# A change to a kernel

A Trainium2 kernel in raw Bass. Each change is traced through the code before it is run; then its result is given, and at the end why.

## The inputs

From the reference program:

~~~python
D_MODEL = 1024
BATCH = 1
SEQ = 256
DEPTH = 2
HEAD_DIM = 64
RMS_EPS = 1e-6
Q_BLOCK = 128
SPARSE_Q_BLOCK = 64
MLA_HEADS = 8
MLA_NOPE = 64
MLA_ROPE = 32
MLA_QK = MLA_NOPE + MLA_ROPE
MLA_V = 64
MLA_Q_RANK = 768
MLA_KV_RANK = 256
ROPE_THETA = 10000.0
MOBA_HEADS = 4
MOBA_BLOCK = 256
MOBA_TOPK = 3
DSA_HEADS = 4
IDX_HEADS = 16
IDX_DIM = 32
DSA_TOPK = 256
D_FF = -(-8 * D_MODEL // (3 * 256)) * 256
IN_WIDTHS = (MLA_Q_RANK, MLA_KV_RANK, MLA_ROPE,
             3 * MOBA_HEADS * HEAD_DIM, 3 * DSA_HEADS * HEAD_DIM,
             IDX_HEADS * IDX_DIM, IDX_DIM, IDX_HEADS, 3 * D_MODEL)
N_IN = sum(IN_WIDTHS)
kernel_name = "hybrid_mla_moba_dsa_gated_block"
_drawn_inputs = setup_inputs
def setup_inputs(seed: int = 0) -> dict:
    key = jax.random.key(seed)
    ks = iter(jax.random.split(key, 32))
    L, D = DEPTH, D_MODEL
    def w(shape, fan_in):
        return jax.random.normal(next(ks), shape, jnp.float32) * fan_in ** -0.5
    def gain(n):
        return 1.0 + 0.02 * jax.random.normal(next(ks), (L, n), jnp.float32)
    return {
        "x": jax.random.normal(next(ks), (BATCH, SEQ, D), jnp.float32),
        "c": jax.random.normal(next(ks), (BATCH, D), jnp.float32),
        "w_ada": w((L, D, 6 * D), D),
        "b_ada": 0.02 * jax.random.normal(next(ks), (L, 6 * D), jnp.float32),
        "norm1": gain(D),
        "w_in": w((L, D, N_IN), D),
        "g_cq": gain(MLA_Q_RANK),
        "w_uq": w((L, MLA_Q_RANK, MLA_HEADS * MLA_QK), MLA_Q_RANK),
        "g_ckv": gain(MLA_KV_RANK),
        "w_ukv": w((L, MLA_KV_RANK, MLA_HEADS * (MLA_NOPE + MLA_V)), MLA_KV_RANK),
        "qn_mla": gain(MLA_QK),
        "kn_mla": gain(MLA_QK),
        "qn_moba": gain(HEAD_DIM),
        "kn_moba": gain(HEAD_DIM),
        "qn_dsa": gain(HEAD_DIM),
        "kn_dsa": gain(HEAD_DIM),
        "w_br_a": w((L, MLA_HEADS * MLA_V, D), MLA_HEADS * MLA_V),
        "w_br_b": w((L, MOBA_HEADS * HEAD_DIM, D), MOBA_HEADS * HEAD_DIM),
        "w_br_c": w((L, DSA_HEADS * HEAD_DIM, D), DSA_HEADS * HEAD_DIM),
        "w_out": w((L, D, D), D),
        "norm2": gain(D),
        "w_gu": w((L, D, 2 * D_FF), D),
        "w_down": w((L, D_FF, D), D_FF),
    }
def setup_inputs(seed=0):
    import zlib
    import numpy as np
    out = dict(_drawn_inputs(seed))
    spreads = {}
    factors = {'g_cq': 8.0,
     'g_ckv': 7.176,
     'qn_mla': 8.0,
     'kn_mla': 8.0,
     'qn_moba': 8.0,
     'kn_moba': 7.447,
     'qn_dsa': 8.0,
     'kn_dsa': 8.0}
    for name, (base, spread) in spreads.items():
        noise = np.random.default_rng([zlib.crc32(name.encode()), seed]).standard_normal(out[name].shape)
        drawn = base * np.exp(spread * noise) if base else spread * noise
        out[name] = __import__('jax').numpy.asarray(drawn.astype(out[name].dtype))
    for name, factor in factors.items():
        out[name] = (out[name] * factor).astype(out[name].dtype)
    return out
~~~

## The kernel

This version passes the check below. Parts that the changes do not touch are left out, as marked.

~~~python
from contextlib import ExitStack
import numpy as np
import concourse.bass as bass
from concourse import mybir
F32 = mybir.dt.float32
F32R = mybir.dt.float32r
ALU = mybir.AluOpType
ACT = mybir.ActivationFunctionType
AX_X = mybir.AxisListType.X
P = 128
D = 1024
T = 256
DEPTH = 2
KT = D // P
TT = T // P
HD = 64
EPS = 1e-6
ROPE_THETA = 10000.0
A_HEADS, A_NOPE, A_ROPE, A_QK, A_V = 8, 64, 32, 96, 64
Q_RANK, KV_RANK = 768, 256
B_HEADS = C_HEADS = 4
IDX_HEADS, IDX_DIM = 16, 32
N_KEEP = min(256, T // 4)
D_FF = -(-8 * D // (3 * 256)) * 256
# ... lines 25 to 31 left out
C_G = C_IW + IDX_HEADS
C_BV = C_B + 2 * B_HEADS * HD
C_CV = C_C + 2 * C_HEADS * HD
RING = 3
SLAB = 2048
PA, PB = 2048, C_G - 2048
CB = PB // 3
FG = D_FF // 256
S_A = 0
S_B = S_A + KT
# ... lines 42 to 46 left out
S_OUT = S_BR + 4
S_FF = S_OUT + 4
S_DOWN0 = S_FF + 4
S_PAIR = S_DOWN0 + 1
NS = S_PAIR + 3 * (FG - 2) + 1
# ... lines 52 to 57 left out
SH1, SC1, G1, SH2, SC2, G2 = (KT * j for j in range(6))
ADA = [(SH1 + c, SC1 + c) for c in range(KT)] + [(G1 + c, G1 + c + 1) for c in range(0, KT, 2)] \
# ... lines 60 to 71 stand in the diff
K_COS = K_ND + P + T
K_SIN = K_COS + TT * A_ROPE
K_FAC = K_SIN + TT * A_ROPE
K_ALL = K_FAC + 2 * TT * 2 * B_HEADS
# ... lines 76 to 82 left out
        at = tok * P
# ... lines 84 to 98 left out
        self.sem, self.per_layer = sem, per_layer
    def at(self, l, n):
        return l * self.per_layer + n
class Chain:
    def __init__(self, eng, event):
        self.eng, self.event, self.n = eng, event, 0
# ... lines 105 to 120 left out
HEADS = [("b", h) for h in range(B_HEADS)] + [("a", h) for h in range(A_HEADS)] + [("c", h) for h in range(C_HEADS)]
NH = len(HEADS)
# ... lines 123 to 128 left out
NORM_BANKS = ((6, 7), (2, 3))
def build(nc, x, c, ada, slabs, vec, gain_rows, const, out):
    with ExitStack() as ctx:
        def sb(name, shape, dt=F32):
            return ctx.enter_context(nc.sbuf_tensor(name, shape, dt))
        def event(name, per_layer):
            return Event(ctx.enter_context(nc.semaphore(name)), per_layer)
        raw = sb("raw", [P, RING, SLAB])
        w_hi = sb("w_hi", [P, RING, SLAB], F32R)
        w_lo = sb("w_lo", [P, RING, SLAB], F32R)
        x_t = sb("x_t", [P, KT, T])
        h_hi = sb("h_hi", [P, KT, T], F32R)
        h_lo = sb("h_lo", [P, KT, T], F32R)
        proj = sb("proj", [P, TT, C_G])
# ... lines 143 to 145 left out
        kz_t = sb("kz_t", [P, 8, T])
        acc = sb("acc", [P, 3072])
        ikz = sb("ikz", [P, 4, T])
        score = sb("score", [P, P + T])
        sel_nd = sb("sel_nd", [P, P + T])
        konst = sb("konst", [P, K_ALL])
        gains = sb("gains", [P, N_GAIN])
        cols = sb("cols", [P, DEPTH, ROWS])
        mod = sb("mod", [P, DEPTH, 48])
        coef = sb("coef", [P, DEPTH, 16])
        cond = sb("cond", [P, D])
        ones = sb("ones", [P, 2])
        rstd = sb("rstd", [P, T])
        small = sb("small", [P, 64])
        eps = small[:, 0:1]
# ... lines 161 to 168 left out
        std_t = small[:, 8:10]
# ... lines 170 to 175 left out
        front_w = front[:, :, :].rearrange("p a b -> p (a b)")
# ... lines 177 to 192 left out
        glu_hi = [yh[:, 512 * i:512 * (i + 1)] for i in range(2)]
# ... lines 194 to 202 stand in the diff
        def gate(g):
            if g < 6:
                at = [C_IQ, 1024, C_C][g // 2]
# ... lines 206 to 216 stand in the diff
        raw_in = [event(f"raw_in{i}", 0) for i in range(RING)]
        gains_in = event("gains_in", 16)
# ... lines 219 to 235 stand in the diff
        pb_done = event("pb_done", 5)
# ... lines 237 to 239 left out
        ik_tp = event("ik_tp", 1)
        iqt_done = event("iqt_done", 2)
        ikz_done = event("ikz_done", 4)
# ... lines 243 to 269 left out
        scored = event("scored", NH)
# ... lines 271 to 276 left out
        pv_done = event("pv_done", NH)
# ... lines 278 to 296 left out
        def _(sp):
            def load(l, s):
                n = l * NS + s
                if n >= RING:
                    sp.wait_ge(lo_ready.sem, n - RING + 1)
                w = slab_words(s)
                sp.dma_start(raw[:, n % RING, 0:w], slabs[l, s, :, 0:w]).then_inc(raw_in[n % RING].sem, 16)
            def load_ada_pro(k):
# ... lines 305 to 311 stand in the diff
            load(0, 1)
            load_ada_pro(2)
            load(0, 2)
# ... lines 315 to 320 stand in the diff
                        if l:
                            sp.wait_ge(mqk_done.sem, mqk_done.at(l - 1, 2))
                        sp.dma_start(gains[:], gain_rows[l].partition_broadcast(P)).then_inc(gains_in.sem, 16)
                    load(l, s)
            for k in range(0, KT, 2):
                sp.wait_ge(x_done.sem, x_done.at(DEPTH - 1, 8 + k + 2))
                sp.dma_start(out[:, k * T:(k + 2) * T], x_t[:, k:k + 2, :].rearrange("p a t -> p (a t)"))\
                    .then_inc(out_stored.sem, 16)
# ... lines 329 to 355 stand in the diff
            def passes(b_out, st_hi, st_lo, mv_hi, mv_lo, start, stop):
                nc.tensor.matmul(b_out, st_hi, mv_hi, start=start, stop=False, skip_group_check=True)
# ... lines 358 to 364 left out
            def channel_slab(slot, tiles, first, final):
# ... lines 366 to 378 stand in the diff
                    last = nc.tensor.transpose(bank[NORM_BANKS[which][1]][:, t * P:(t + 1) * P], rs_rep[:, t, :], ident)
                last.then_inc(rs_tp.sem, 1)
            def gate_slab(l, g, tiles=(0, 1)):
                s = gate_slab_no(g)
                slot = slab(l, s)
# ... lines 384 to 390 left out
            def token_slab(l, s, n_k, k0, width, n_chunk, cw, b0, first, final):
                slot = slab(l, s)
                for t in range(TT):
                    for ch in range(n_chunk):
                        for kk in range(n_k):
# ... lines 396 to 401 left out
                            last = nc.tensor.matmul(o, a_hi, w_lo[:, slot, at:at + cw], start=False,
                                                    stop=(final and kk == n_k - 1))
# ... lines 404 to 414 stand in the diff
                        hh, hl = h_hi[:, k, t * P:(t + 1) * P], h_lo[:, k, t * P:(t + 1) * P]
# ... lines 416 to 422 stand in the diff
                                last.then_inc(pa_done.sem, 1)
                    last.then_inc(slab_used.sem, 1)
                for k in range(KT):
                    slot = slab(l, S_B + k)
                    for t in range(TT):
                        hh, hl = h_hi[:, k, t * P:(t + 1) * P], h_lo[:, k, t * P:(t + 1) * P]
                        for cc in range(3):
                            if k == 0:
                                pe.wait_ge(chunk_out.sem, chunk_out.at(l, 3 * t + cc + 1))
                            wh, wl = w_hi[:, slot, CB * cc:CB * (cc + 1)], w_lo[:, slot, CB * cc:CB * (cc + 1)]
# ... lines 433 to 549 left out
                for hf in range(2):
# ... lines 551 to 560 left out
                    slot = slab(l, s)
                    branch(slot, banks[0], 0, 0, 4).then_inc(slab_used.sem, 1)
                    slot = slab(l, s + 1)
# ... lines 564 to 568 left out
                for o in range(4):
# ... lines 570 to 573 left out
                    slot = slab(l, S_OUT + o)
                    hi, lo = [h_hi[:, 4 * kh + k, :] for k in range(4)], [h_lo[:, 4 * kh + k, :] for k in range(4)]
                    for m in range(4):
                        last = channel_tile(slot, bank[(6, 0)[ch] + m // 2][:, (m % 2) * T:(m % 2 + 1) * T], m * P,
                                            [512 * k for k in range(4)], hi, lo, m % 2 == 0, kh == 0, kh == 1)
                        if m == 3:
                            last.then_inc(slab_used.sem, 1)
                        elif kh and m == 1:
                            last.then_inc(xo_done.sem, 1)
# ... lines 583 to 592 stand in the diff
                    pe.wait_ge(glu_done.sem, glu_done.at(l, i - 1))
                    for kg in range(2):
                        slot = slab(l, gu_slab(i, kg))
                        hi, lo = [h_hi[:, 4 * kg + k, :] for k in range(4)], [h_lo[:, 4 * kg + k, :] for k in range(4)]
                        channel_slab(slot, [(bank[4 + 2 * par + e][:, m * T:(m + 1) * T], 256 * e + m * P,
                                             [512 * k for k in range(4)], hi, lo, m == 0)
                                            for e in range(2) for m in range(2)],
                                     kg == 0, kg == 1).then_inc(slab_used.sem, 1)
                def gate_up_tiles(slot, k, i):
                    for e in range(2):
                        for m in range(2):
                            col = 1024 * (k % 2) + 512 * i + 256 * e + m * P
# ... lines 605 to 608 left out
                def down(i):
                    par = i % 2
                    slot = slab(l, down_slab(i))
# ... lines 612 to 614 left out
                    for m in range(KT):
                        last = channel_tile(slot, bank[m // 2][:, (m % 2) * T:(m % 2 + 1) * T], m * P, [0, D], hi, lo,
                                            m % 2 == 0, i == 0, i == FG - 1)
# ... lines 618 to 625 stand in the diff
                    for k in (2 * q, 2 * q + 1):
                        pe.wait_ge(hlo_done.sem, hlo_done.at(l, KT + k + 1))
                        gate_up_tiles(slot, k, 0)
                        last = gate_up_tiles(slot, k, 1)
                    last.then_inc(slab_used.sem, 1)
                slots = [slab(l, S_FF + 2), slab(l, S_FF + 3)]
                for i in range(2):
                    for k in range(4, KT):
# ... lines 634 to 636 left out
                        if i == 1 and k % 2:
                            last.then_inc(slab_used.sem, 1)
# ... lines 639 to 641 left out
                for i in range(2, FG):
                    gate_up(i)
# ... lines 644 to 659 stand in the diff
            def hi(l, s):
                n, w = l * NS + s, slab_words(s)
                act.wait_ge(raw_in[n % RING].sem, 16 * (n // RING + 1))
                if n >= RING:
# ... lines 664 to 691 stand in the diff
                nc.scalar.activation(gate(g), bank[gate_bank(g)][:, :], ACT.Tanh, scale=0.5).then_inc(gate_out.sem, 1)
            def pass_a_out(l, n):
                if n < 7:
                    act.wait_ge(pa_done.sem, pa_done.at(l, n + 1))
                else:
                    act.wait_ge(slab_used.sem, slab_used.at(l, S_A + KT))
                at = PB + 512 * (n % 4)
                nc.scalar.activation(proj[:, n // 4, at:at + 512], bank[n][:, :], ACT.Copy).then_inc(chunk_out.sem, 1)
            def pass_b_out(l, n):
                if n < 5:
                    act.wait_ge(pb_done.sem, pb_done.at(l, n + 1))
                else:
                    act.wait_ge(slab_used.sem, slab_used.at(l, S_B + KT))
                at = CB * (n % 3)
# ... lines 706 to 722 stand in the diff
                hi(l, S_B + 1)
# ... lines 724 to 729 left out
                for j in range(2):
                    nc.scalar.activation(iq_t[:, 2 * j:2 * j + 2, :].rearrange("p a t -> p (a t)"), bank[6 + j][:, :],
                                         ACT.Copy).then_inc(iqt_done.sem, 1)
# ... lines 733 to 737 left out
                for n in range(6):
# ... lines 739 to 744 stand in the diff
                            act.wait_ge(cq_ss.sem, cq_ss.at(l, t + 1))
# ... lines 746 to 749 left out
                for k in range(KT):
                    nc.scalar.activation(y_hi[:, k, :], bank[k // 2][:, (k % 2) * T:(k % 2 + 1) * T], ACT.Copy,
                                         scale=cols[:, l, R_GQ + k:R_GQ + k + 1]).then_inc(cq_hi.sem, 1)
# ... lines 753 to 759 left out
                for m, n in ((0, Q_RANK), (1, KV_RANK)):
                    nc.scalar.activation(ssc[:, 2 * m:2 * m + 2], ssc[:, 2 * m:2 * m + 2], ACT.Sqrt, bias=eps,
                                         scale=1.0 / n).then_inc(cq_std.sem, 1)
# ... lines 763 to 773 left out
                for t in range(TT):
                    for ch in range(2):
                        at = t * Q_RANK + 384 * ch
                        nc.scalar.activation(q_a[:, at:at + 384], bank[2 * t + ch][:, 0:384], ACT.Copy,
                                             scale=ssc[:, t:t + 1]).then_inc(uq_out.sem, 1)
# ... lines 779 to 822 left out
                def expo(n):
# ... lines 824 to 826 left out
                    for t, (c0, c1) in enumerate(((0, P), (P, P + T))):
                        nc.scalar.activation(p_sb[n % 4][:, c0:c1], p_sb[n % 4][:, c0:c1], ACT.Exp,
                                             bias=negmax[n % 2][:, t:t + 1], scale=slope,
# ... lines 830 to 847 left out
                for hf in range(2):
                    for m in range(2):
                        hi(l, S_BR + 2 + 2 * hf + m)
                    for q in range(2):
                        act.wait_ge(m_done.sem, m_done.at(l, 2 * hf + q + 1))
                        k = 4 * hf + 2 * q
                        nc.scalar.activation(h_hi[:, k:k + 2, :].rearrange("p a t -> p (a t)"),
                                             merged(hf)[:, 512 * q:512 * (q + 1)], ACT.Copy, scale=0.5)\
# ... lines 856 to 866 stand in the diff
                    if i == 0:
                        act.wait_ge(gu_first.sem, gu_first.at(l, 1))
                    else:
                        act.wait_ge(slab_used.sem, slab_used.at(l, (S_FF + 3 if i == 1 else gu_slab(i, 1)) + 1))
                    nc.scalar.activation(silu_g[par], bank[4 + 2 * par][:, :], ACT.Silu).then_inc(silu_done.sem, 1)
                    act.wait_ge(glu_done.sem, glu_done.at(l, i + 1))
                    nc.scalar.activation(glu_hi[par], glu[par], ACT.Copy).then_inc(glu_hi_done.sem, 1)
# ... lines 874 to 886 left out
                hi(l, down_slab(FG - 1))
# ... lines 888 to 899 stand in the diff
                nc.vector.tensor_tensor(w_lo[:, n % RING, 0:w], raw[:, n % RING, 0:w], w_hi[:, n % RING, 0:w],
                                        ALU.subtract).then_inc(lo_ready.sem, 1)
            def ada_sum(place, l, tile):
                for e, col in enumerate(ADA[tile]):
                    w = place[:, D * e:D * (e + 1)]
                    ins = nc.vector.tensor_tensor_reduce(w, w, cond[:], 1.0, cols[:, l, col:col + 1], ALU.mult, ALU.add,
                                                         mod[:, l, col:col + 1])
                ins.then_inc(ada_used.sem, 1)
            state = {"ada": 0}
# ... lines 909 to 916 stand in the diff
                at, row = (SC2, R_N2) if which else (SC1, R_N1)
# ... lines 918 to 920 left out
            def norm_rs(l, which):
# ... lines 922 to 968 stand in the diff
                                          proj[:, t, C_IK:C_IK + IDX_DIM].unsqueeze(1).to_broadcast([P, 4, IDX_DIM]))\
                        .then_inc(ikrep_done.sem, 1)
# ... lines 971 to 982 stand in the diff
                    nc.vector.tensor_copy(ikz[q, r, :], bank[6][q, 0:T]).then_inc(ikz_done.sem, 1)
# ... lines 984 to 989 stand in the diff
                    nc.vector.scalar_tensor_tensor(out=y_lo[:, k, :], in0=bank[k // 2][:, (k % 2) * T:(k % 2 + 1) * T],
# ... lines 991 to 996 stand in the diff
                        .then_inc(pss_done.sem, 1)
                pair_sums(0, ss16)
# ... lines 999 to 1004 stand in the diff
                sin = konst[:, K_SIN:K_SIN + TT * A_ROPE].rearrange("p (t d) -> p t d", t=TT)
# ... lines 1006 to 1011 left out
                link(nc.vector.tensor_tensor(krw[:, :, half:], kr[:, :, 0:half], sin[:, :, half:], ALU.mult))
# ... lines 1013 to 1018 stand in the diff
                    v = proj[:, :, base:base + 512].rearrange("p t (g d) -> p t g d", d=HD)
# ... lines 1020 to 1135 left out
                for n in range(NH + 5):
# ... lines 1137 to 1140 left out
                    if 5 <= n < NH + 4 and n % 2:
                        pair = (n - 5) // 2
                        dve.wait_ge(y_hi_done.sem, y_hi_done.at(l, pair + 1))
                        nc.vector.tensor_tensor(y_lo[:, PAIR_Y[pair], :], bank[2 + pair % 2][:, 0:T],
                                                y_hi[:, PAIR_Y[pair], :], ALU.subtract).then_inc(y_lo_done.sem, 1)
# ... lines 1146 to 1148 left out
                        if step < 16:
                            top_keys(step // 8, 1)
# ... lines 1151 to 1162 stand in the diff
                                                       scalar=1.0, in1=bank[banks[0] + q][:, :], op0=ALU.add,
                                                       op1=ALU.mult).then_inc(m_first.sem, 1)
                    dve.wait_ge(m_first.sem, m_first.at(l, 2 * hf + 2))
                    dve.wait_ge(slab_used.sem, slab_used.at(l, S_BR + 2 * hf + 2))
                    for q in range(2):
# ... lines 1168 to 1176 left out
                        nc.vector.tensor_tensor(m_, m_, dst[2], ALU.add).then_inc(m_done.sem, 1)
                    for q in range(2):
                        k = 4 * hf + 2 * q
                        dve.wait_ge(m_hi.sem, m_hi.at(l, 2 * hf + q + 1))
                        nc.vector.scalar_tensor_tensor(out=h_lo[:, k:k + 2, :].rearrange("p a t -> p (a t)"),
                                                       in0=merged(hf)[:, 512 * q:512 * (q + 1)], scalar=0.5,
                                                       in1=h_hi[:, k:k + 2, :].rearrange("p a t -> p (a t)"),
# ... lines 1184 to 1191 stand in the diff
                    if k == 4:
                        lo(l, S_FF + 1)
                    if k % 4 == 0:
                        dve.wait_ge(xo_done.sem, xo_done.at(l, k // 4 + 1))
                    elif k % 4 == 2:
                        dve.wait_ge(slab_used.sem, slab_used.at(l, S_OUT + 3 + k // 4))
# ... lines 1198 to 1203 left out
                def glu_step(i):
# ... lines 1205 to 1208 left out
                    dve.wait_ge(glu_hi_done.sem, glu_hi_done.at(l, i + 1))
                    nc.vector.tensor_tensor(glu_lo[par], glu[par], glu_hi[par], ALU.subtract)\
# ... lines 1211 to 1217 stand in the diff
                lo(l, S_FF + 3)
# ... lines 1219 to 1232 left out
                    ada_step(i)
# ... lines 1234 to 1242 stand in the diff
                        dve.wait_ge(slab_used.sem, slab_used.at(l, NS))
                    nc.vector.scalar_tensor_tensor(out=x_t[:, k, :], in0=bank[k // 2][:, (k % 2) * T:(k % 2 + 1) * T],
                                                   scalar=mod[:, l, G2 + k:G2 + k + 1], in1=x_t[:, k, :], op0=ALU.mult,
                                                   op1=ALU.add).then_inc(x_done.sem, 1)
# ... lines 1247 to 1284 left out
        for e, col in enumerate(cols):
# ... lines 1286 to 1309 left out
~~~

## The check

Each version is built for the chip and then run in the instruction-level simulator with its race detector on. The run must end, and the outputs must be finite and agree with the reference within bounds. A version can fail by a data race, a semaphore race, a deadlock, NaN or inf, wrong values, a read of memory that it has not written, or a refusal by the build. The simulator fills memory that was never written with NaN and refuses most reads of bytes that still belong to an earlier tile. The race detector takes semaphore waits and drains, with what follows from them, as order. Queue order serves between TensorE's matmuls and transposes, except in the row-tile case below; on another engine it does not order a compute instruction's write after an earlier compute instruction's read, whatever the distance. It also counts as data races, when nothing orders them, two engines on one PSUM bank and 32-partition quadrant, reads included; two matmuls from different row tiles of one tiling mode into one bank and quadrant; and two Pool instructions in which different Q7 cores both read or both write the same 16 partitions, the cores being counted from each operand's start partition. A wait on an engine's compute instruction covers its earlier compute instructions. Most reads of SBUF or PSUM bytes last written under another tensor's name are refused, padding included.

## Change 1, to the kernel above

~~~diff
--- before.py
+++ after.py
@@ -60,12 +60,12 @@
     + [(SH2 + c, SC2 + c) for c in range(KT)] + [(G2 + c, G2 + c + 1) for c in range(0, KT, 2)]
 A_P, A_B, A_W, A_F = 0, 8, 12, 20
 N_ADA = len(ADA)
-ADA_B = [(0, A_B + i) for i in range(4)]
-ADA_W = [(0, A_W + i) for i in range(8)]
-ADA_F = [(0, A_F + i) for i in range(4)] + [(1, A_P + i) for i in range(8)] + [(1, A_W + i) for i in range(8)]
-ADA_B1 = [(1, A_B + i) for i in range(4)]
-ADA_F1 = [(1, A_F + i) for i in range(4)]
-ADA_SEQ = ADA_B + ADA_W + ADA_F + ADA_B1 + ADA_F1
+ADA_SEQ = []
+for _l in range(DEPTH):
+    _tiles = [(_l, A_B + i) for i in range(12)]
+    ADA_SEQ += [(*_tiles[i], i % 3) for i in range(6)] + [(*_tiles[i], i % 2) for i in range(6, 12)]
+    _tiles = [(_l, A_F + i) for i in range(4)] + ([(_l + 1, A_P + i) for i in range(8)] if _l + 1 < DEPTH else [])
+    ADA_SEQ += [(*t, i % 3) for i, t in enumerate(_tiles)]
 K_ID = 0
 K_CM = K_ID + P
 K_ND = K_CM + P + T
@@ -194,9 +194,11 @@
         glu_lo = [yl[:, 512 * i:512 * (i + 1)] for i in range(2)]
         ada_pro = [front_w[:, 2048 * i:2048 * (i + 1)] for i in range(4)] \
             + [acc[:, 0:2048], proj[:, 0, 0:2048], proj[:, 1, 0:2048]]
-        ada_raw = [front_w[:, 2048 * i:2048 * (i + 1)] for i in range(2)]
-        norm_sq = [proj[:, 0, 2048 + T * i:2048 + T * (i + 1)] for i in range(4)]
+        ada_raw = [front_w[:, 2048 * i:2048 * (i + 1)] for i in range(2)] + [acc[:, 0:2048]]
+        norm_sq = [proj[:, i // 2, 2048 + 2 * T * (i % 2):2048 + 2 * T * (i % 2 + 1)] for i in range(4)]
         norm_x = [proj[:, 1, 2048 + T * i:2048 + T * (i + 1)] for i in range(4)]
+        norm_h = [proj[:, 0, 2048 + T * i:2048 + T * (i + 1)] for i in range(4)]
+        ones_row = sel_nd[0:1, T:T + P]
         rs_rep = sel_nd[:, 0:T].rearrange("p (t m) -> p t m", t=TT)
         def merged(hf):
             return proj[:, hf, 0:1024]
@@ -206,11 +208,13 @@
                 return proj[:, g % 2, at:at + 512]
             return own[:, (g - 6) * 512:(g - 5) * 512]
         bank = [ctx.enter_context(nc.psum_tensor(f"bank{i}", [P, 512], F32)) for i in range(8)]
-        x_in = event("x_in", 0)
+        x_in = [event(f"x_in{m}", 0) for m in range(2)]
         konst_in = event("konst_in", 0)
         vec_in = event("vec_in", 0)
         cond_in = event("cond_in", 0)
+        cond_row = event("cond_row", 0)
         cond_ok = event("cond_ok", 0)
+        ident_in = event("ident_in", 0)
         ones_ok = event("ones_ok", 0)
         zeros_ok = event("zeros_ok", 0)
         apro_in = [event(f"apro_in{i}", 0) for i in range(KT)]
@@ -219,17 +223,19 @@
         hi_ready = event("hi_ready", NS)
         lo_ready = event("lo_ready", NS)
         slab_used = event("slab_used", NS)
-        ada_in = [event(f"ada_in{i}", 0) for i in range(2)]
+        ada_in = [event(f"ada_in{i}", 0) for i in range(3)]
         ada_used = event("ada_used", 0)
         coef_done = event("coef_done", 2)
         x_done = event("x_done", 16)
-        sq_done = event("sq_done", 16)
-        ss_done = event("ss_done", 16)
+        sqv_done = event("sqv_done", 0)
+        sq_done = event("sq_done", 8)
+        ss_done = event("ss_done", 2)
         std_done = event("std_done", 2)
         rs_done = event("rs_done", 2)
         rs_tp = event("rs_tp", 2)
         rstd_done = event("rstd_done", 2)
-        hn_done = event("hn_done", 16)
+        xr_done = event("xr_done", 8)
+        hs_done = event("hs_done", 16)
         hhi_done = event("hhi_done", 16)
         hlo_done = event("hlo_done", 16)
         pa_done = event("pa_done", 7)
@@ -305,7 +311,10 @@
                 if k == 7:
                     sp.wait_ge(coef_done.sem, 1)
                 sp.dma_start(ada_pro[k % 7], ada[0, A_P + k]).then_inc(apro_in[k].sem, 16)
-            sp.dma_start(x_t[:, :, :].rearrange("p a t -> p (a t)"), x).then_inc(x_in.sem, 16)
+            sp.dma_start(cond[0:1, :], c.unsqueeze(0)).then_inc(cond_in.sem, 16)
+            for m in range(2):
+                sp.dma_start(x_t[:, 4 * m:4 * m + 4, :].rearrange("p a t -> p (a t)"),
+                             x[:, 4 * T * m:4 * T * (m + 1)]).then_inc(x_in[m].sem, 16)
             load_ada_pro(0)
             load(0, 0)
             load_ada_pro(1)
@@ -315,6 +324,7 @@
             for k in range(3, KT):
                 load_ada_pro(k)
                 load(0, k)
+            sp.dma_start(konst[:, P:], const[:, P:]).then_inc(konst_in.sem, 16)
             for l in range(DEPTH):
                 for s in range(KT if l == 0 else 0, NS):
                     if s == S_B:
@@ -329,27 +339,42 @@
             sp.wait_ge(out_stored.sem, 16 * KT // 2)
         @block.gpsimd
         def _(pool):
+            nc.gpsimd.memset(eps, EPS).then_inc(zeros_ok.sem, 1)
+            nc.gpsimd.memset(ones_row, 1.0).then_inc(ones_ok.sem, 1)
             nc.gpsimd.memset(ones[:], 1.0).then_inc(ones_ok.sem, 1)
-            nc.gpsimd.memset(eps, EPS).then_inc(zeros_ok.sem, 1)
             nc.gpsimd.memset(kz_t[:], 0.0).then_inc(zeros_ok.sem, 1)
             nc.gpsimd.memset(ikz[:], 0.0).then_inc(zeros_ok.sem, 1)
             def load_ada(n):
-                pool.wait_ge(ada_used.sem, KT + n - 1 if n > 1 else KT)
-                l, tile = ADA_SEQ[n]
-                pool.dma_start(ada_raw[n % 2], ada[l, tile]).then_inc(ada_in[n % 2].sem, 16)
+                l, tile, place = ADA_SEQ[n]
+                before = [i for i in range(n) if ADA_SEQ[i][2] == place]
+                pool.wait_ge(ada_used.sem, KT + (before[-1] + 1 if before else 0))
+                pool.dma_start(ada_raw[place], ada[l, tile]).then_inc(ada_in[place].sem, 16)
             n = 0
             for l in range(DEPTH):
-                for _ in range(4):
+                for _ in range(10):
                     load_ada(n)
                     n += 1
-                pool.wait_ge(scored.sem, scored.at(l, NH))
-                for _ in range(len(ADA_W) + len(ADA_F) if l == 0 else len(ADA_F1)):
+                pool.wait_ge(scored.sem, scored.at(l, B_HEADS + A_HEADS))
+                for _ in range(2):
+                    load_ada(n)
+                    n += 1
+                pool.wait_ge(pv_done.sem, pv_done.at(l, NH))
+                for _ in range(12 if l + 1 < DEPTH else 4):
                     load_ada(n)
                     n += 1
         @block.tensor
         def _(pe):
             pe.wait_ge(ones_ok.sem, 1)
-            pe.wait_ge(konst_in.sem, 16)
+            pe.wait_ge(cond_in.sem, 16)
+            for m in range(2):
+                last = nc.tensor.matmul(bank[m][:, :], ones_row, cond[0:1, 512 * m:512 * (m + 1)], start=True, stop=True)
+            last.then_inc(cond_row.sem, 1)
+            def busy(n):
+                for _ in range(n):
+                    nc.tensor.matmul(bank[2][:, 0:T], kz_t[:, 0, 0:P], kz_t[:, 0, :], start=True, stop=True)
+            pe.wait_ge(zeros_ok.sem, 2)
+            busy(5)
+            pe.wait_ge(ones_ok.sem, 2)
             def slab(l, s):
                 pe.wait_ge(lo_ready.sem, lo_ready.at(l, s + 1))
                 return (l * NS + s) % RING
@@ -366,13 +391,20 @@
                 for o, col, offs, act_hi, act_lo, opens in tiles:
                     last = channel_tile(slot, o, col, offs, act_hi, act_lo, opens, first, final)
                 return last
-            def norm_sum(l, which, k):
-                pe.wait_ge(sq_done.sem, sq_done.at(l, 8 * which + k + 1))
+            def norm_sum(l, which, p):
+                if l == 0 and which == 0 and p < 2:
+                    pe.wait_ge(sqv_done.sem, p + 1)
+                else:
+                    pe.wait_ge(sq_done.sem, sq_done.at(l, 4 * which + p - 1))
                 b = bank[NORM_BANKS[which][0]]
-                for t in range(TT):
-                    last = nc.tensor.matmul(b[:, t:t + 1], norm_sq[k % 4][:, t * P:(t + 1) * P], ones[:, 0:1],
-                                            start=(k == 0 and t == 0), stop=(k == KT - 1), skip_group_check=True)
-                last.then_inc(ss_done.sem, 1)
+                for kk in range(2):
+                    for t in range(TT):
+                        at = kk * T + t * P
+                        last = nc.tensor.matmul(b[:, t:t + 1], norm_sq[p][:, at:at + P], ones[:, 0:1],
+                                                start=(p == 0 and kk == 0 and t == 0), stop=(p == 3 and kk == 1),
+                                                skip_group_check=True)
+                if p == 3:
+                    last.then_inc(ss_done.sem, 1)
             def norm_spread(l, which):
                 pe.wait_ge(rs_done.sem, rs_done.at(l, which + 1))
                 for t in range(TT):
@@ -404,11 +436,31 @@
                 last.then_inc(slab_used.sem, 1)
             for l in range(DEPTH):
                 if l == 0:
-                    for k in range(KT):
-                        norm_sum(0, 0, k)
+                    for p in range(4):
+                        norm_sum(0, 0, p)
+                    busy(3)
+                    pe.wait_ge(ident_in.sem, 16)
                 norm_spread(l, 0)
+                if l == 0:
+                    busy(4)
                 pe.wait_ge(rstd_done.sem, rstd_done.at(l, 1))
                 for k in range(KT):
+                    if k == 0:
+                        pe.wait_ge(hi_ready.sem, hi_ready.at(l, S_A + 1))
+                        pe.wait_ge(hhi_done.sem, hhi_done.at(l, 1))
+                        slot = (l * NS + S_A) % RING
+                        tiles = [(bank[4 * t + cc][:, :], slice(t * P, (t + 1) * P), slice(512 * cc, 512 * (cc + 1)))
+                                 for t in range(TT) for cc in range(4)]
+                        for o, at, col in tiles:
+                            nc.tensor.matmul(o, h_hi[:, 0, at], w_hi[:, slot, col], start=True, stop=False)
+                        pe.wait_ge(hlo_done.sem, hlo_done.at(l, 1))
+                        for o, at, col in tiles:
+                            nc.tensor.matmul(o, h_lo[:, 0, at], w_hi[:, slot, col], start=False, stop=False)
+                        slab(l, S_A)
+                        for o, at, col in tiles:
+                            last = nc.tensor.matmul(o, h_hi[:, 0, at], w_lo[:, slot, col], start=False, stop=False)
+                        last.then_inc(slab_used.sem, 1)
+                        continue
                     slot = slab(l, S_A + k)
                     pe.wait_ge(hlo_done.sem, hlo_done.at(l, k + 1))
                     for t in range(TT):
@@ -416,7 +468,7 @@
                         for cc in range(4):
                             wh, wl = w_hi[:, slot, 512 * cc:512 * (cc + 1)], w_lo[:, slot, 512 * cc:512 * (cc + 1)]
                             o = bank[4 * t + cc][:, :]
-                            nc.tensor.matmul(o, hh, wh, start=(k == 0), stop=False)
+                            nc.tensor.matmul(o, hh, wh, start=False, stop=False)
                             nc.tensor.matmul(o, hl, wh, start=False, stop=False)
                             last = nc.tensor.matmul(o, hh, wl, start=False, stop=(k == KT - 1))
                             if k == KT - 1 and 4 * t + cc < 7:
@@ -583,10 +635,9 @@
                         if o == 3 and m in (1, 2):
                             if m == 1:
                                 pe.wait_ge(m_done.sem, m_done.at(l, 4))
-                            norm_sum(l, 1, 2 * m - 2)
-                            norm_sum(l, 1, 2 * m - 1)
-                for k in range(4, KT):
-                    norm_sum(l, 1, k)
+                            norm_sum(l, 1, m - 1)
+                for p in range(2, 4):
+                    norm_sum(l, 1, p)
                 norm_spread(l, 1)
                 def gate_up(i):
                     par = i % 2
@@ -618,8 +669,8 @@
                         if i == FG - 1 and m < KT - 1:
                             if m % 2:
                                 last.then_inc(xd_done.sem, 1)
-                            if l + 1 < DEPTH and m >= 3:
-                                norm_sum(l + 1, 0, m - 3)
+                            if l + 1 < DEPTH and m == 5:
+                                norm_sum(l + 1, 0, 0)
                     last.then_inc(slab_used.sem, 1)
                 for q in range(2):
                     slot = slab(l, S_FF + q)
@@ -644,16 +695,12 @@
                     down(i - 1)
                 down(FG - 1)
                 if l + 1 < DEPTH:
-                    for k in range(4, KT):
-                        norm_sum(l + 1, 0, k)
+                    for p in range(1, 4):
+                        norm_sum(l + 1, 0, p)
         @block.scalar
         def _(act):
             nc.scalar.dma_start(cols[:, :, :].rearrange("p l r -> p (l r)"), vec).then_inc(vec_in.sem, 16)
-            nc.scalar.dma_start(cond[:], c.partition_broadcast(P)).then_inc(cond_in.sem, 16)
-            nc.scalar.dma_start(konst[:], const).then_inc(konst_in.sem, 16)
-            act.wait_ge(cond_in.sem, 16)
-            nc.scalar.activation(cond[:], cond[:], ACT.Silu).then_inc(cond_ok.sem, 1)
-            act.wait_ge(zeros_ok.sem, 3)
+            nc.scalar.dma_start(konst[:, 0:P], const[:, 0:P]).then_inc(ident_in.sem, 16)
             link = Chain(act, act_chain)
             def table(func):
                 link(nc.scalar.activation(small[:, 7:8], eps, func))
@@ -664,28 +711,41 @@
                     act.wait_ge(slab_used.sem, n - RING + 1)
                 nc.scalar.activation(w_hi[:, n % RING, 0:w], raw[:, n % RING, 0:w], ACT.Copy).then_inc(hi_ready.sem, 1)
             def norm_squares(l, which):
-                table(ACT.Sqrt)
+                for p in range(4):
+                    if which:
+                        act.wait_ge(x_done.sem, x_done.at(l, 2 * p + 2))
+                    elif l:
+                        act.wait_ge(x_done.sem, x_done.at(l - 1, 8 + 2 * p + 2))
+                    elif p < 2:
+                        continue
+                    else:
+                        act.wait_ge(x_in[1].sem, 16)
+                    nc.scalar.activation(norm_sq[p], x_t[:, 2 * p:2 * p + 2, :].rearrange("p a t -> p (a t)"),
+                                         ACT.Square).then_inc(sq_done.sem, 1)
+            def norm_std(l, which):
+                act.wait_ge(ss_done.sem, ss_done.at(l, which + 1))
+                nc.scalar.activation(std_t, bank[NORM_BANKS[which][0]][:, 0:TT], ACT.Sqrt, bias=eps, scale=1.0 / D)\
+                    .then_inc(std_done.sem, 1)
+            def norm_scaled(l, which, k):
+                act.wait_ge(xr_done.sem, xr_done.at(l, 4 * which + k // 2 + 1))
+                if k >= 4:
+                    act.wait_ge(hlo_done.sem, hlo_done.at(l, KT * which + k - 3))
+                at = (SH2 if which else SH1) + k
+                nc.scalar.activation(norm_h[k % 4], norm_x[k % 4], ACT.Identity, bias=mod[:, l, at:at + 1],
+                                     scale=coef[:, l, 8 * which + k:8 * which + k + 1]).then_inc(hs_done.sem, 1)
+            def norm_hi(l, which, k):
+                act.wait_ge(hs_done.sem, hs_done.at(l, KT * which + k + 1))
+                nc.scalar.activation(h_hi[:, k, :], norm_h[k % 4], ACT.Copy).then_inc(hhi_done.sem, 1)
+            def norm_tiles(l, which):
+                norm_scaled(l, which, 0)
                 for k in range(KT):
-                    if which:
-                        act.wait_ge(x_done.sem, x_done.at(l, k + 1))
-                    elif l:
-                        act.wait_ge(x_done.sem, x_done.at(l - 1, 8 + k + 1))
-                    elif k == 0:
-                        act.wait_ge(x_in.sem, 16)
-                    if k >= 4:
-                        act.wait_ge(ss_done.sem, ss_done.at(l, 8 * which + k - 3))
-                    nc.scalar.activation(norm_sq[k % 4], x_t[:, k, :], ACT.Square).then_inc(sq_done.sem, 1)
-            def norm_scale(l, which):
-                sums, spread = NORM_BANKS[which]
-                act.wait_ge(ss_done.sem, ss_done.at(l, 8 * which + KT))
-                nc.scalar.activation(std_t, bank[sums][:, 0:TT], ACT.Sqrt, bias=eps, scale=1.0 / D)\
-                    .then_inc(std_done.sem, 1)
-                act.wait_ge(rs_tp.sem, rs_tp.at(l, which + 1))
-                nc.scalar.activation(rstd[:], bank[spread][:, 0:T], ACT.Copy).then_inc(rstd_done.sem, 1)
-            def norm_hi(l, which, k):
-                act.wait_ge(hn_done.sem, hn_done.at(l, KT * which + k + 1))
-                shift = mod[:, l, (SH2 if which else SH1) + k:(SH2 if which else SH1) + k + 1]
-                nc.scalar.activation(h_hi[:, k, :], norm_x[k % 4], ACT.Identity, bias=shift).then_inc(hhi_done.sem, 1)
+                    if k == 0:
+                        norm_hi(l, which, 0)
+                        norm_scaled(l, which, 1)
+                        continue
+                    if k + 1 < KT:
+                        norm_scaled(l, which, k + 1)
+                    norm_hi(l, which, k)
             def gate_act(l, g):
                 s = gate_slab_no(g)
                 act.wait_ge(slab_used.sem, slab_used.at(l, s + 1))
@@ -706,17 +766,25 @@
                 nc.scalar.activation(proj[:, n // 3, at:at + CB], bank[n][:, 0:CB], ACT.Copy).then_inc(chunk_out.sem, 1)
             for l in range(DEPTH):
                 if l == 0:
+                    act.wait_ge(zeros_ok.sem, 1)
+                    table(ACT.Silu)
+                    act.wait_ge(cond_row.sem, 1)
+                    for m in range(2):
+                        nc.scalar.activation(cond[:, 512 * m:512 * (m + 1)], bank[m][:, :], ACT.Silu)\
+                            .then_inc(cond_ok.sem, 1)
+                    table(ACT.Sqrt)
                     norm_squares(0, 0)
+                    norm_std(0, 0)
                     hi(0, S_A)
-                    norm_scale(0, 0)
-                    norm_hi(0, 0, 0)
-                    for k in range(1, KT):
-                        hi(0, S_A + k)
+                    for k in range(KT):
+                        act.wait_ge(coef_done.sem, k + 1)
+                        norm_scaled(0, 0, k)
                         norm_hi(0, 0, k)
+                        if k + 1 < KT:
+                            hi(0, S_A + k + 1)
                 else:
-                    norm_scale(l, 0)
-                    for k in range(KT):
-                        norm_hi(l, 0, k)
+                    norm_std(l, 0)
+                    norm_tiles(l, 0)
                     for k in range(2, KT):
                         hi(l, S_A + k)
                 hi(l, S_B)
@@ -739,6 +807,7 @@
                     pass_b_out(l, n)
                 hi(l, S_UQ)
                 act.wait_ge(chunk_out.sem, chunk_out.at(l, 14))
+                act.wait_ge(ada_used.sem, KT + (24 if l else 0) + 6)
                 for m, (c0, n) in enumerate(((0, Q_RANK), (Q_RANK, KV_RANK))):
                     for t in range(TT):
                         if m:
@@ -856,11 +925,11 @@
                             .then_inc(m_hi.sem, 1)
                 for s in range(S_OUT + 2, S_FF + 2):
                     hi(l, s)
+                table(ACT.Sqrt)
                 norm_squares(l, 1)
+                norm_std(l, 1)
                 hi(l, S_FF + 2)
-                norm_scale(l, 1)
-                for k in range(KT):
-                    norm_hi(l, 1, k)
+                norm_tiles(l, 1)
                 table(ACT.Silu)
                 def silu_glu(i):
                     par = i % 2
@@ -888,12 +957,18 @@
                 if l + 1 < DEPTH:
                     for k in range(2):
                         hi(l + 1, S_A + k)
+                    table(ACT.Sqrt)
                     norm_squares(l + 1, 0)
         @block.vector
         def _(dve):
             link = Chain(dve, dve_chain)
+            for p in range(2):
+                if p == 0:
+                    dve.wait_ge(x_in[0].sem, 16)
+                xs = x_t[:, 2 * p:2 * p + 2, :].rearrange("p a t -> p (a t)")
+                nc.vector.tensor_tensor(norm_sq[p], xs, xs, ALU.mult).then_inc(sqv_done.sem, 1)
             dve.wait_ge(vec_in.sem, 16)
-            dve.wait_ge(cond_ok.sem, 1)
+            dve.wait_ge(cond_ok.sem, 2)
             def lo(l, s):
                 n, w = l * NS + s, slab_words(s)
                 dve.wait_ge(hi_ready.sem, n + 1)
@@ -909,8 +984,9 @@
             def ada_next(count=1):
                 for _ in range(count):
                     n = state["ada"]
-                    dve.wait_ge(ada_in[n % 2].sem, 16 * (n // 2 + 1))
-                    ada_sum(ada_raw[n % 2], *ADA_SEQ[n])
+                    l, tile, place = ADA_SEQ[n]
+                    dve.wait_ge(ada_in[place].sem, 16 * sum(t[2] == place for t in ADA_SEQ[:n + 1]))
+                    ada_sum(ada_raw[place], l, tile)
                     state["ada"] = n + 1
             def scale_coef(l, which, k0, n):
                 dve.wait_ge(ada_used.sem, KT + state["ada"] if l or which else k0 + 1)
@@ -922,47 +998,52 @@
                 dve.wait_ge(std_done.sem, std_done.at(l, which + 1))
                 link(nc.vector.reciprocal(rs_t, std_t))
                 nc.vector.tensor_copy(rs_rep, rs_t.unsqueeze(2).to_broadcast([P, TT, P])).then_inc(rs_done.sem, 1)
-            def norm_scaled(l, which, k):
-                if k == 0:
-                    dve.wait_ge(rstd_done.sem, rstd_done.at(l, which + 1))
-                if k >= 4:
-                    dve.wait_ge(hhi_done.sem, hhi_done.at(l, KT * which + k - 3))
-                nc.vector.scalar_tensor_tensor(out=norm_x[k % 4], in0=x_t[:, k, :],
-                                               scalar=coef[:, l, 8 * which + k:8 * which + k + 1], in1=rstd[:],
-                                               op0=ALU.mult, op1=ALU.mult).then_inc(hn_done.sem, 1)
+                dve.wait_ge(rs_tp.sem, rs_tp.at(l, which + 1))
+                nc.vector.tensor_copy(rstd[:], bank[NORM_BANKS[which][1]][:, 0:T]).then_inc(rstd_done.sem, 1)
+                dve.wait_ge(rstd_done.sem, rstd_done.at(l, which + 1))
+            def norm_by_token(l, which, p):
+                if p >= 2:
+                    dve.wait_ge(hs_done.sem, hs_done.at(l, KT * which + 2 * p - 2))
+                nc.vector.tensor_tensor(proj[:, 1, 2048 + 2 * T * (p % 2):2048 + 2 * T * (p % 2 + 1)]
+                                        .rearrange("p (a t) -> p a t", a=2), x_t[:, 2 * p:2 * p + 2, :],
+                                        rstd[:, :].unsqueeze(1).to_broadcast([P, 2, T]), ALU.mult)\
+                    .then_inc(xr_done.sem, 1)
             def norm_lo(l, which, k):
                 dve.wait_ge(hhi_done.sem, hhi_done.at(l, KT * which + k + 1))
-                at = (SH2 if which else SH1) + k
-                nc.vector.scalar_tensor_tensor(out=h_lo[:, k, :], in0=norm_x[k % 4], scalar=mod[:, l, at:at + 1],
-                                               in1=h_hi[:, k, :], op0=ALU.add, op1=ALU.subtract)\
+                nc.vector.tensor_tensor(h_lo[:, k, :], norm_h[k % 4], h_hi[:, k, :], ALU.subtract)\
                     .then_inc(hlo_done.sem, 1)
             def norm_tiles(l, which):
-                norm_scaled(l, which, 0)
+                norm_by_token(l, which, 0)
+                norm_by_token(l, which, 1)
                 for k in range(KT):
-                    if k + 1 < KT:
-                        norm_scaled(l, which, k + 1)
                     norm_lo(l, which, k)
+                    if k % 2 and k < 4:
+                        norm_by_token(l, which, 2 + k // 2)
+            dve.wait_ge(x_in[1].sem, 16)
             for l in range(DEPTH):
                 if l == 0:
                     for k in range(KT):
                         dve.wait_ge(apro_in[k].sem, 16)
                         ada_sum(ada_pro[k % 7], 0, A_P + k)
                         scale_coef(0, 0, k, 1)
+                        dve.sem_inc(coef_done.sem, 1)
                         if k == 0:
-                            dve.sem_inc(coef_done.sem, 1)
                             norm_rs(0, 0)
-                        norm_scaled(0, 0, k)
-                        if k != 1:
-                            lo(0, S_A + max(k - 1, 0))
+                            norm_by_token(0, 0, 0)
+                            norm_by_token(0, 0, 1)
+                        lo(0, S_A + k)
                         norm_lo(0, 0, k)
-                    lo(0, S_A + KT - 1)
+                        if k in (1, 3):
+                            norm_by_token(0, 0, 2 + k // 2)
                 else:
                     norm_rs(l, 0)
                     norm_tiles(l, 0)
                     for k in range(2, KT):
                         lo(l, S_A + k)
                 lo(l, S_B)
+                ada_next()
                 lo(l, S_B + 1)
+                ada_next()
                 dve.wait_ge(chunk_out.sem, chunk_out.at(l, 8))
                 for t in range(TT):
                     nc.vector.tensor_copy(ik_rep[:, t, :].rearrange("p (r d) -> p r d", r=4),
@@ -971,12 +1052,13 @@
                 lo(l, S_B + 2)
                 ada_next()
                 lo(l, S_B + 3)
+                ada_next()
                 lo(l, S_B + 4)
+                lo(l, S_B + 5)
                 ada_next()
-                lo(l, S_B + 5)
                 lo(l, S_B + 6)
+                lo(l, S_B + 7)
                 ada_next()
-                lo(l, S_B + 7)
                 dve.wait_ge(ik_tp.sem, ik_tp.at(l, 1))
                 for r in range(4):
                     q = slice(32 * r, 32 * r + 32)
@@ -984,6 +1066,7 @@
                 lo(l, S_GATE0)
                 ada_next()
                 lo(l, S_GATE0 + 1)
+                ada_next()
                 lo(l, S_UQ)
                 for k in range(KT):
                     dve.wait_ge(cq_hi.sem, cq_hi.at(l, 2 * (k // 2) + 2))
@@ -991,6 +1074,7 @@
                                                    scalar=cols[:, l, R_GQ + k:R_GQ + k + 1], in1=y_hi[:, k, :],
                                                    op0=ALU.mult, op1=ALU.subtract).then_inc(cq_lo.sem, 1)
                 lo(l, S_UQ + 1)
+                ada_next()
                 def pair_sums(kind, ss):
                     dve.wait_ge(psq_done.sem, psq_done.at(l, kind + 1))
                     nc.vector.tensor_reduce(ss, acc[:, 0:1024].rearrange("p (m d) -> p m d", d=HD), AX_X, ALU.add)\
@@ -999,6 +1083,7 @@
                 dve.wait_ge(cq_std.sem, cq_std.at(l, 2))
                 nc.vector.reciprocal(ssc, ssc).then_inc(cq_rstd.sem, 1)
                 dve.wait_ge(gains_in.sem, gains_in.at(l, 16))
+                dve.wait_ge(konst_in.sem, 16)
                 kr = proj[:, :, C_KR:C_KR + A_ROPE]
                 half = A_ROPE // 2
                 cos = konst[:, K_COS:K_COS + TT * A_ROPE].rearrange("p (t d) -> p t d", t=TT)
@@ -1013,6 +1098,7 @@
                 link(nc.vector.tensor_tensor(krr, krr, krw, ALU.add))
                 dve.sem_inc(kr_done.sem, 1)
                 lo(l, S_UQ + 2)
+                ada_next()
                 pair_sums(1, ss16b)
                 def pair_norm(kind, base, ss, g0, fac):
                     dve.wait_ge(pstd_done.sem, pstd_done.at(l, kind + 1))
@@ -1151,12 +1237,12 @@
                     if n == 11:
                         link(nc.vector.tensor_scalar(score[:], score[:], TAKEN / 2, NEG, ALU.is_ge, ALU.mult))
                         link(nc.vector.tensor_tensor(sel_nd[:], score[:], neg_dist, ALU.add))
+                    if n in (15, 17):
+                        ada_next()
                 for hf in range(2):
                     banks = BR_BANKS[hf]
                     for m in range(2):
                         lo(l, S_BR + 2 + 2 * hf + m)
-                    if l == 0:
-                        ada_next(2)
                     dve.wait_ge(slab_used.sem, slab_used.at(l, S_BR + 2 * hf + 1))
                     for q in range(2):
                         nc.vector.scalar_tensor_tensor(out=merged(hf)[:, 512 * q:512 * (q + 1)], in0=gate(2 * hf + q),
@@ -1184,8 +1270,6 @@
                                                        op0=ALU.mult, op1=ALU.subtract).then_inc(m_lo.sem, 1)
                 lo(l, S_OUT + 2)
                 lo(l, S_OUT + 3)
-                if l == 0:
-                    ada_next(4)
                 scale_coef(l, 1, 0, KT)
                 lo(l, S_FF)
                 for k in range(KT):
@@ -1211,7 +1295,7 @@
                         .then_inc(glu_lo_done.sem, 1)
                 def ada_step(i):
                     if l == 0:
-                        ada_next(2 if i < FG - 1 else 0)
+                        ada_next(2 if i == 5 else 1)
                     elif 2 <= i < 6:
                         ada_next()
                 lo(l, S_FF + 2)
@@ -1234,9 +1318,10 @@
                 lo(l, down_slab(FG - 1))
                 if l + 1 < DEPTH:
                     scale_coef(l + 1, 0, 0, KT)
-                    for k in range(2):
-                        lo(l + 1, S_A + k)
+                    lo(l + 1, S_A)
                 for k in range(KT):
+                    if l + 1 < DEPTH and k == 4:
+                        lo(l + 1, S_A + 1)
                     if k < KT - 2 and k % 2 == 0:
                         dve.wait_ge(xd_done.sem, xd_done.at(l, k // 2 + 1))
                     elif k == KT - 2:
~~~

### Trace

1. Hunks in order.
- ADA_SEQ becomes (layer, tile, place) triples.
- `ada_raw` gains `acc[:, 0:2048]`. `norm_sq` becomes four 512-wide places over proj[0] and proj[1]. `norm_h` and `ones_row` are new views.
- Events: x_in is split; cond_row, ident_in, sqv_done, xr_done and hs_done are new; hn_done goes.
- SP: one row of `c`, x in two halves, `konst[:, P:]`.
- Pool: memset order and `load_ada` waits.
- PE: `cond` is spread by a K=1 matmul, `busy` is added, `norm_sum` goes by pairs, slab S_A is issued in three sweeps.
- ACT: squares, std, scaled and hi are split apart. The `zeros_ok` wait drops from 3 to 1, and a wait on `ada_used` is added.
- DVE: first squares, rstd copy, `norm_by_token`, `norm_lo`, moved `ada_next` and `lo` calls.

2. ADA counts. Layer 0 has 12 + 4 + 8 = 24 tiles and layer 1 has 12 + 4 = 16, so 40 in all. Pool issues 10 + 2 + 12, then 10 + 2 + 4. DVE calls in a layer's body: after S_B, S_B+1, S_B+2, S_B+3, S_B+5, S_B+7 (6), S_GATE0, S_GATE0+1, UQ+1, UQ+2 (10), then n = 15 and 17 (12). D_FF = 2816, so FG = 11. `ada_next(2 if i == 5 else 1)` over i = 0..10 gives 12; the old `if i < FG - 1 else 0` shows that i reached 10. Layer 1 takes four. The counts agree.
Tile order: A_B and A_W are the first 12, so `scale_coef(l, 1, ...)` has SC2. G2 is in the first four FFN steps, and the next layer's A_P follows.

3. Places. Index 2 goes to acc after `ada_used >= 8`, index 5 after 8+3, index 10 (place 0) after 8+9, index 14 (place 2) after 8+6 and `pv_done`. DVE waits 16 times the number of uses of that place, so each place has one DMA in flight per semaphore. acc is next written by ACT's squares, guarded by `act.wait_ge(ada_used.sem, KT + (24 if l else 0) + 6)`: tiles 2 and 5 are among the first six. That wait cannot block for ever, since the sixth `ada_next` follows lo(S_B+7), which needs only ACT's earlier hi calls.
Is front free until index 9 is consumed after UQ+2, and acc free after `pv_done`? The aliases of front, q_a and glu are left out, so no fault can be shown there.

4. Start of `cond`. `ones_row` is sel_nd[0:1, 256:384], inside 384 columns and beside rs_rep at 0:256. Its memset now makes the first `ones_ok` increment, and PE waits for 1. SP writes cond[0:1]; PE waits `cond_in` 16. The matmul has K=1, M=128, N=512, one bank each. ACT waits `cond_row` before reading banks 0 and 1 and overwriting `cond`, so the PE read precedes that write. DVE waits `cond_ok` 2. Legal and ordered.

5. `busy` reads kz_t after `zeros_ok >= 2`: increments are eps, then kz_t. It writes bank 2 columns 0:256, which nobody reads; bank 2 is reopened in pass A with start=True. `ones[:, 0:1]` is covered by `ones_ok` 2.

6. Who now waits for the ikz memset, the third `zeros_ok`? The printed ACT wait for 3 is gone. DVE writes `ikz[q, r, :]` after `ik_tp`. Before that it has taken six `ada_in` waits. Those DMAs are issued by Pool after the ikz memset, in Pool's program order. The check says a wait on an engine's compute instruction covers its earlier compute instructions; Pool's `dma_start` is such an instruction, whose descriptors the Trainium skill places on the Q7 cores (DMA page). Read so, the memset is ordered before the copy. The link is thinner than a semaphore on the memset, and remains the main doubt, since a DMA's increment is a completion of the transfer.

7. konst. PE waits `ident_in` before the first transpose. The remainder is loaded by SP, and DVE waits `konst_in` 16 before cos and sin; later mask and factor uses come after that on DVE. Users in left-out lines cannot be checked.

8. Sums. Layer 0: DVE makes pairs 0 and 1 (sqv 1, 2); ACT makes 2 and 3 (sq 1, 2), and PE asks `sq_done.at(0, p-1)` = 1, 2. For which=1 it asks 3..6; ACT totals 2+4 = 6. Layer 1 asks 7..10, then 11..14; totals are 10 and 14. `ss_done` rises once per norm: 1, 2, 3, 4. Each pair has its own place, so none is reused within a norm.

9. norm_h overlays norm_sq[0:2], norm_x overlays norm_sq[2:4]. ACT passes `ss_done` before writing norm_h; DVE passes `std_done` before writing norm_x. Bank 7 (or 3) is read by DVE after `rs_tp`, and PE reopens it only after `rstd_done` or later. DVE waits for its own rstd write. Good.

10. Tile pipeline. `norm_by_token` p=2 waits hs 2, p=3 waits hs 4: the two places it overwrites have been read. ACT k=4 waits hlo 1 before norm_h[0] is rewritten, which also covers its own earlier read through hhi. Trip by trip: ACT scaled0, hi0, scaled1, scaled2, hi1, scaled3, hi2, scaled4 (xr 3, hlo 1). DVE bt0, bt1, lo0, lo1, bt2, lo2, lo3, bt3. bt2 needs hs 2; lo3 needs hi3, which follows scaled4, which needs bt2: already issued. scaled6 needs xr 4 from bt3, after lo3. No cycle.
Layer 0: ACT hi(S_A), then per k scaled, hi, hi(S_A+k+1). DVE's lo(S_A+k) is met by the preceding trip. `coef_done` reaches 8, one per k; SP's k=7 load needs only 1.

11. Slab S_A: PE waits hi_ready and hhi, opens eight banks with start=True, then adds hl and the w_lo sweep. Later k use start=False and stop at k=7. Bank readers of 0, 1, 6, 7 finished before `rstd_done` or hhi. Layer 1's x reads of banks 0..3 precede `rstd_done` on DVE.

12. Layer end. PE at m == 5 waits for pair 0, needing x_done 10, from DVE k=0,1 after the m=1 `xd_done`. DVE first needs lo(1, S_A), whose hi waits on slab NS-3. lo(1, S_A+1) at k=4 needs hi waiting on slab NS-2, still before the last down slab. No cycle.

13. pass_a_out writes over norm_h and norm_x only after PE has passed the last hlo, and ACT has waited hs_done for its reads. Closed.

14. Weighing. No certain fault appears. The riskiest new access is DVE's write to ikz now that no wait on `zeros_ok` 3 is printed; `dve.wait_ge(ada_in[place].sem, ...)` on DMAs that Pool issues after the memset closes it. Hidden aliases of front and acc come second. The forecast is a pass, with a data race the likeliest failure.

Verdict before the run: it passes the check (chance of passing: 66 in 100).

### Result

The version failed with a data race.

~~~text
RaceCondition: Single-core race (core 0)
WRITE(ikz) without proper synchronization with prior op WRITE(ikz) which is Pool instruction #9, but this WRITE is only synchronized with Pool instructions through #8.
Prior Instruction I-372 :  PL Memset out=[dt.float32@ikz_set:[[1024, 128], [1, 1024]]] mode=Const constant=0  update:S[zeros_ok]++1
Current Instruction I-8876 : DVE TensorCopy wait:S[ik_tp]>=1 out=[dt.float32@ikz_set:[[1024, 32], [1, 256]]] in=[dt.float32@bank6_set:[[512, 32], [1, 256]]]  update:S[ikz_done]++1
~~~

## Trying a fix

The message pairs Pool's `memset(ikz[:], 0.0)`, instruction #9, which makes the third `zeros_ok` increment, with DVE's copy of `bank[6][q, 0:T]` into `ikz[q, r, :]`. The copy waits for `ik_tp`; its order reaches Pool only through #8, which fits PE's `zeros_ok` wait for 2, after the `kz_t` memset. The change dropped ACT's wait from 3 to 1. Step 6 suspected this but relied on `ada_in`: those DMAs are issued after the memset, yet their completion does not show that the memset completed. The repair must put the `ikz` memset before the copy. A wait for 3 on DVE, beside the `ik_tp` wait, does so and leaves ACT's early start alone. The printed uses of `kz_t`, `eps` and `ones` have their waits.

~~~diff
--- before.py
+++ after.py
@@ -1060,4 +1060,5 @@
                 lo(l, S_B + 7)
                 ada_next()
+                dve.wait_ge(zeros_ok.sem, 3)
                 dve.wait_ge(ik_tp.sem, ik_tp.at(l, 1))
                 for r in range(4):
~~~

Pool makes exactly three `zeros_ok` increments and needs nothing from DVE before them, so the wait ends and orders the `ikz` memset before all four copies; PE's later reads inherit that order through `ikz_done`. In layer 1 the count still holds. The remaining risk is a fault hidden behind this one: left-out users of `konst`, or aliases of `front_w` and `acc` under the moved ADA loads. Chance of passing: 80 in 100.

The patched version passed the check.

The run confirms that the wait for 3 orders the `ikz` memset before the copies, and that no further fault showed in this check; the patched version was not run on a chip. The patch cures the fault. It gives up only DVE's freedom to reach these copies before Pool's last memset has ended. The same wait at the head of the DVE block would also serve. That PE's later reads inherit the order rests on left-out lines.

## Why change 1 failed

A semaphore wait proves what raised that semaphore, and what was ordered before it. A DMA's increment reports that its data landed, as the Trainium skill's DMA page describes; it is not the completion of a compute instruction that the issuing engine was given earlier. Before the change, ACT waited for all three memsets ahead of its first `hi`, and DVE inherited that through `hi_ready`.

On a chip a late memset would wipe the copied keys. The memset is issued at the start and the copy far later, so whether it would ever show is unclear; not run.

The trace in hindsight. Step 6 went wrong, and step 14 rested the verdict on it. It visited the right place and named the lost wait, but closed it with "Pool's `dma_start` is such an instruction". The rule in the check, "A wait on an engine's compute instruction covers its earlier compute instructions", was assumed to reach through a DMA's completion semaphore. The step even wrote that "a DMA's increment is a completion of the transfer" and did not follow that through.

Counting the printed waits would have shown it: they ask `zeros_ok` for 1 on ACT and 2 on PE, and none for 3, while three memsets raise it.

To carry over. When a change lowers or removes a wait on a counted semaphore, check for each instruction that raises it that a remaining wait, or some other order, still puts that instruction's completion before another engine reads or writes the bytes it wrote. Do not count the completion of a DMA issued later by the same engine as proof that the engine's earlier memset is done, unless a wait or an explicit drain had put the memset's completion before that DMA was issued.
